# A change to a kernel

A Trainium2 kernel in Tile for eight cores. Each change is traced through the code before it is run; then its result is given, and at the end why.

## The reference

~~~python
import math
import jax, jax.numpy as jnp
from jax import lax
import numpy as np
D_MODEL = 1024
BATCH = 1
SEQ = 512
DEPTH = 1
N_Q_HEADS = 8
N_KV_HEADS = 2
HEAD_DIM = 64
ATTN_WIDTH = N_Q_HEADS * HEAD_DIM
WINDOW = 128
BLOCK = 128
CONV_WIDTH = D_MODEL - ATTN_WIDTH
CONV_K = 3
QKV_COLS = (N_Q_HEADS + 2 * N_KV_HEADS) * HEAD_DIM
IN_COLS = QKV_COLS + 3 * CONV_WIDTH
N_EXPERTS = 32
TOP_K = 4
D_FF = D_MODEL
SWIGLU_ALPHA = 1.702
SWIGLU_LIMIT = 7.0
MOE_BLOCK = 128
EPS = 1e-5
kernel_name = "hymba_conv_swa_sink_alibi_moe"
def rmsnorm(x, g):
    x32 = x.astype(jnp.float32)
    y = x32 * lax.rsqrt(jnp.mean(x32 * x32, axis=-1, keepdims=True) + EPS)
    return (y * g.astype(jnp.float32)).astype(x.dtype)
def alibi_slopes(n_heads):
    return jnp.exp2(-8.0 * jnp.arange(1, n_heads + 1, dtype=jnp.float32) / n_heads)
def sliding_window_attention(q, k, v, sinks):
    bsz, s_len = q.shape[0], q.shape[1]
    nb = s_len // BLOCK
    grp = N_Q_HEADS // N_KV_HEADS
    qb = q.reshape(bsz, nb, BLOCK, N_KV_HEADS, grp, HEAD_DIM)
    kb = k.reshape(bsz, nb, BLOCK, N_KV_HEADS, HEAD_DIM)
    vb = v.reshape(bsz, nb, BLOCK, N_KV_HEADS, HEAD_DIM)
    def band(t):
        prev = jnp.concatenate([jnp.zeros_like(t[:, :1]), t[:, :-1]], axis=1)
        return jnp.concatenate([prev, t], axis=2)
    kband, vband = band(kb), band(vb)
    scale = 1.0 / math.sqrt(HEAD_DIM)
    s = jnp.einsum('bnqhgd,bnshd->bnhgqs', qb, kband,
                   preferred_element_type=jnp.float32) * scale
    qi = jnp.arange(BLOCK)[:, None]
    kj = jnp.arange(2 * BLOCK)[None, :]
    dist = qi + BLOCK - kj
    kpos = jnp.arange(nb)[:, None, None] * BLOCK + kj[None] - BLOCK
    valid = (dist >= 0) & (dist < WINDOW) & (kpos >= 0)
    slopes = alibi_slopes(N_Q_HEADS).reshape(N_KV_HEADS, grp)
    s = s - slopes[:, :, None, None] * dist.astype(jnp.float32)
    s = jnp.where(valid[None, :, None, None], s, -jnp.inf)
    sink = sinks.astype(jnp.float32).reshape(N_KV_HEADS, grp)[None, None, :, :, None, None]
    sink = jnp.broadcast_to(sink, s.shape[:-1] + (1,))
    p = jax.nn.softmax(jnp.concatenate([s, sink], axis=-1), axis=-1)[..., :-1]
    o = jnp.einsum('bnhgqs,bnshd->bnqhgd', p.astype(v.dtype), vband)
    return o.reshape(bsz, s_len, ATTN_WIDTH)
def short_conv(b_gate, c_gate, x_in, conv_w):
    u = c_gate * x_in
    s_len = u.shape[1]
    u_pad = jnp.pad(u, ((0, 0), (CONV_K - 1, 0), (0, 0)))
    y = (conv_w[0] * u_pad[:, 0:s_len]
         + conv_w[1] * u_pad[:, 1:s_len + 1]
         + conv_w[2] * u_pad[:, 2:s_len + 2])
    return b_gate * y
def clamped_swiglu(hu):
    x_glu, x_lin = hu[..., :D_FF], hu[..., D_FF:]
    x_glu = jnp.minimum(x_glu, SWIGLU_LIMIT)
    x_lin = jnp.clip(x_lin, -SWIGLU_LIMIT, SWIGLU_LIMIT)
    return x_glu * jax.nn.sigmoid(SWIGLU_ALPHA * x_glu) * (x_lin + 1.0)
def moe(h, w_router, b_router, w1, b1, w2, b2):
    bsz, s_len, d = h.shape
    n_tok = bsz * s_len
    xt = h.reshape(n_tok, d)
    logits = (xt @ w_router + b_router).astype(jnp.float32)
    top_val, top_idx = lax.top_k(logits, TOP_K)
    gates = jax.nn.softmax(top_val, axis=-1).astype(h.dtype)
    nk = n_tok * TOP_K
    e_flat = top_idx.reshape(nk)
    tok_flat = jnp.arange(nk, dtype=jnp.int32) // TOP_K
    g_flat = gates.reshape(nk)
    order = jnp.argsort(e_flat)
    e_sorted, tok_sorted, g_sorted = e_flat[order], tok_flat[order], g_flat[order]
    counts = jnp.bincount(e_flat, length=N_EXPERTS)
    padded = (counts + MOE_BLOCK - 1) // MOE_BLOCK * MOE_BLOCK
    starts = jnp.cumsum(counts) - counts
    pstarts = jnp.cumsum(padded) - padded
    pends = pstarts + padded
    dest = pstarts[e_sorted] + (jnp.arange(nk, dtype=jnp.int32) - starts[e_sorted])
    n_rows = (nk + MOE_BLOCK - 1) // MOE_BLOCK * MOE_BLOCK + N_EXPERTS * MOE_BLOCK
    n_blocks = n_rows // MOE_BLOCK
    row_tok = jnp.full((n_rows,), n_tok, jnp.int32).at[dest].set(tok_sorted)
    row_gate = jnp.zeros((n_rows,), h.dtype).at[dest].set(g_sorted)
    blk_start = jnp.arange(n_blocks, dtype=jnp.int32) * MOE_BLOCK
    blk_expert = jnp.minimum(jnp.searchsorted(pends, blk_start, side='right'), N_EXPERTS - 1)
    x_pad = jnp.concatenate([xt, jnp.zeros((1, d), xt.dtype)], axis=0)
    x_rows = x_pad[row_tok].reshape(n_blocks, MOE_BLOCK, d)
    def expert_block(args):
        xb, e = args
        act = clamped_swiglu(xb @ w1[e] + b1[e])
        return act @ w2[e] + b2[e]
    y_rows = lax.map(expert_block, (x_rows, blk_expert)).reshape(n_rows, d)
    out = jax.ops.segment_sum(y_rows * row_gate[:, None], row_tok, num_segments=n_tok + 1)[:n_tok]
    return out.reshape(bsz, s_len, d)
def setup_float32(seed: int = 0) -> dict:
    key = jax.random.key(0)
    ks = jax.random.split(key, 16)
    f32 = jnp.float32
    nrm = lambda k, shape, scale: jax.random.normal(k, shape, f32) * scale
    return {
        'x': nrm(ks[0], (BATCH, SEQ, D_MODEL), 1.0),
        'g_mix': 1.0 + nrm(ks[1], (DEPTH, D_MODEL), 0.02),
        'w_in': nrm(ks[2], (DEPTH, D_MODEL, IN_COLS), D_MODEL ** -0.5),
        'conv_w': nrm(ks[3], (DEPTH, CONV_K, CONV_WIDTH), CONV_K ** -0.5),
        'sinks': nrm(ks[4], (DEPTH, N_Q_HEADS), 0.5),
        'g_attn_out': 1.0 + nrm(ks[5], (DEPTH, ATTN_WIDTH), 0.02),
        'g_conv_out': 1.0 + nrm(ks[6], (DEPTH, CONV_WIDTH), 0.02),
        'w_out': nrm(ks[7], (DEPTH, D_MODEL, D_MODEL), D_MODEL ** -0.5),
        'g_ffn': 1.0 + nrm(ks[8], (DEPTH, D_MODEL), 0.02),
        'w_router': nrm(ks[9], (DEPTH, D_MODEL, N_EXPERTS), D_MODEL ** -0.5),
        'b_router': nrm(ks[10], (DEPTH, N_EXPERTS), 0.01),
        'w1': nrm(ks[11], (DEPTH, N_EXPERTS, D_MODEL, 2 * D_FF), D_MODEL ** -0.5),
        'b1': nrm(ks[12], (DEPTH, N_EXPERTS, 2 * D_FF), 0.02),
        'w2': nrm(ks[13], (DEPTH, N_EXPERTS, D_FF, D_MODEL), D_FF ** -0.5),
        'b2': nrm(ks[14], (DEPTH, N_EXPERTS, D_MODEL), 0.02),
        'g_final': 1.0 + nrm(ks[15], (D_MODEL,), 0.02),
    }
def reference_float32(x, g_mix, w_in, conv_w, sinks, g_attn_out, g_conv_out, w_out,
              g_ffn, w_router, b_router, w1, b1, w2, b2, g_final):
    bsz, s_len, _ = x.shape
    split_at = [ATTN_WIDTH, ATTN_WIDTH + N_KV_HEADS * HEAD_DIM, QKV_COLS,
                QKV_COLS + CONV_WIDTH, QKV_COLS + 2 * CONV_WIDTH]
    for l in range(DEPTH):
        h = rmsnorm(x, g_mix[l])
        p = h @ w_in[l]
        q, k, v, b_gate, c_gate, x_in = jnp.split(p, split_at, axis=-1)
        q = q.reshape(bsz, s_len, N_Q_HEADS, HEAD_DIM)
        k = k.reshape(bsz, s_len, N_KV_HEADS, HEAD_DIM)
        v = v.reshape(bsz, s_len, N_KV_HEADS, HEAD_DIM)
        attn = sliding_window_attention(q, k, v, sinks[l])
        conv = short_conv(b_gate, c_gate, x_in, conv_w[l])
        mix = jnp.concatenate([rmsnorm(attn, g_attn_out[l]),
                               rmsnorm(conv, g_conv_out[l])], axis=-1)
        x = x + mix @ w_out[l]
        h = rmsnorm(x, g_ffn[l])
        x = x + moe(h, w_router[l], b_router[l], w1[l], b1[l], w2[l], b2[l])
    return rmsnorm(x, g_final)
_drawn_inputs = setup_float32
def setup_float32(seed=0):
    import zlib
    import numpy as np
    out = dict(_drawn_inputs(seed))
    spreads = {}
    factors = {'b1': 6.77, 'b2': 7.859, 'g_final': 2.865}
    for name, (base, spread) in spreads.items():
        noise = np.random.default_rng([zlib.crc32(name.encode()), seed]).standard_normal(out[name].shape)
        drawn = base * np.exp(spread * noise) if base else spread * noise
        out[name] = __import__('jax').numpy.asarray(drawn.astype(out[name].dtype))
    for name, factor in factors.items():
        out[name] = (out[name] * factor).astype(out[name].dtype)
    return out
def setup_inputs():
    return {k: jnp.asarray(v).astype(jnp.bfloat16) for k, v in setup_float32(0).items()}
def reference(**inputs):
    out = reference_float32(**{k: v.astype(jnp.float32) for k, v in inputs.items()})
    return jax.tree.map(lambda v: v.astype(jnp.bfloat16), out)
~~~

## The kernel

This version passes the check below. Parts that the changes do not touch are left out, as marked.

~~~python
import math
import numpy as np
# ... lines 3 to 8 stand in the diff
F32 = mybir.dt.float32
EPS = 1e-5
C = 96
ALL = [list(range(8))]
def input_shard_spec():
    ax = ("core_a", "core_b", "hbm")
    return {
        "sinks": (None, ax),
        "conv_w": (None, None, ax),
        "w1": (None, ax, None, None),
# ... lines 19 to 56 stand in the diff
        tc.sbuf_pool(name="w", bufs=10) as wpool,
        tc.sbuf_pool(name="d", bufs=2) as dp,
        tc.psum_pool(name="ps", bufs=1) as psp,
    ):
        def T(name, shape, dt=BF, p=pool, tag=None):
            return p.tile(list(shape), dt, name=name, tag=tag or name)
        cnt = [0]
        def P(tag, shape, dt=F32):
            cnt[0] += 1
            return psp.tile(list(shape), dt, name=f"p{cnt[0]}", tag=f"b{tag}")
# ... lines 67 to 71 left out
        G = T("G", [64, 32])
        mkp = T("mkp", [128, 7, 4])
        Gm = T("Gm", [128, 4, 4])
        rs = T("rs", [128, 4, 1024])
        fo = T("fo", [128, 512])
        fin = hall[:].rearrange("p a (b f) -> p (a b) f", b=2)
        with tc.collective(
# ... lines 79 to 110 stand in the diff
                    r0 = hh * 512 + cc0 * 64
                    nc.sync.dma_start(
# ... lines 113 to 257 stand in the diff
                nc.vector.tensor_tensor_reduce(
                    out=sb[:, n, j0:256], in0=ps[:, j0:256], in1=bia[:, j0:256], scale=0.125, scalar=snk[:, 0:1],
# ... lines 260 to 313 stand in the diff
            pC = P(3, [128, 512])
            for c in range(8):
                for rr, pp in ((0, pA), (1, pC)):
                    for hh in range(2):
                        nc.tensor.matmul(
                            pp[64 * hh:64 * hh + 64, :], lhsT=mx[64 * rr:64 * rr + 64, c, :],
                            rhs=wo[64 * rr:64 * rr + 64, c, 512 * hh:512 * hh + 512], start=(c == 0), stop=(c == 7))
                if c == 2:
                    psq = P(4, [128, 2])
                    for hh in range(2):
                        for c_ in range(8):
# ... lines 325 to 330 stand in the diff
            nc.scalar.activation(xc[:], pC[:], AF.Copy, scale=rac[:, 1:2])
            nc.vector.scalar_tensor_tensor(out=x1[:], in0=pA[:], scalar=rac[:, 0:1], in1=xo[:], op0=ALU.mult, op1=ALU.add)
            nc.vector.tensor_tensor(out=x1[:], in0=x1[:], in1=xc[:], op=ALU.add)
            s2 = T("s2", [128, 1], F32)
            nc.scalar.activation(junk[:, 0:512], x1[:], AF.Square, accum_out=s2[:])
# ... lines 336 to 346 left out
            def send_h(hh):
                i = cc.remote_dma_broadcast_einops(
                    hall[:, :, 512 * hh:512 * hh + 512], h_own[64 * hh:64 * hh + 64, :], remote_sem=cc.sems[1 + hh],
                    repeat="R (a q) f -> S (R q) a f", sizes={"a": 4, "q": 16})
                cc.wait_inc(cc.sems[1 + hh], i, acquire=[hall[:, :, 512 * hh:512 * hh + 512]])
            send_h(0)
            pl = P(6, [64, 32])
            for j in range(8):
                hh, jj = divmod(j, 4)
                nc.tensor.matmul(pl[:], lhsT=x1T[:, jj, 64 * hh:64 * hh + 64], rhs=wrf[:, j, :], start=(j == 0), stop=(j == 7))
            lg = T("lg", [64, 32], F32)
            nc.vector.scalar_tensor_tensor(out=lg[:], in0=pl[:], scalar=r2[0:64, 0:1], in1=brb[:], op0=ALU.mult, op1=ALU.add)
            m8 = T("m8", [64, 8], F32)
            nc.vector.max(out=m8[:], in_=lg[:])
            nc.vector.tensor_scalar(out=M[:], in0=lg[:], scalar1=m8[:, 3:4], scalar2=None, op0=ALU.is_ge)
            i = cc.remote_dma_broadcast_einops(
# ... lines 363 to 368 stand in the diff
            nc.scalar.activation(eg[:], lg[:], AF.Exp, bias=nm0[:, 0:1])
            tiny2 = T("tiny2", [64, 1], F32)
            nc.scalar.activation(tiny2[:], eg[:, 0:1], AF.Sigmoid)
            em = T("em", [64, 32], F32)
# ... lines 373 to 378 left out
            i = cc.remote_dma_broadcast_einops(
                Gm[:], G[:], remote_sem=cc.sems[4], rearrange="R (a q) (S e) -> S (R q) a e", sizes={"a": 4, "q": 16})
            cc.wait_inc(cc.sems[4], i, acquire=[Gm[:]])
            mk = mkp[:, 3:7, :]
            pc = P(7, [128, 4, 4])
            nc.tensor.matmul(pc[:], lhsT=upp, rhs=mk, start=True, stop=False)
            for a in range(1, 4):
                nc.tensor.matmul(pc[:], lhsT=ones[:], rhs=mkp[:, 3 - a:7 - a, :], start=False, stop=(a == 3))
            pos = T("pos", [128, 4, 4], F32)
# ... lines 388 to 393 stand in the diff
                    nc.vector.tensor_scalar(out=p_[:, a, :], in0=iota, scalar1=pos[:, a, e:e + 1], scalar2=None, op0=ALU.is_equal)
                Pe[e] = p_
            def build_g(e, bank):
                pg = T("pg", [128, 4, C], BF, dp)
                for a in range(4):
                    nc.vector.tensor_scalar(out=pg[:, a, :], in0=iota, scalar1=pos[:, a, e:e + 1], scalar2=Gf[:, a, e:e + 1], op0=ALU.is_equal, op1=ALU.mult)
                pt = P(bank, [C, 4, 128], BF)
                for a in range(4):
                    nc.tensor.transpose(pt[:, a, :], pg[:, a, :], idb)
                g_ = T(f"PGT{e}", [C, 4, 128])
                nc.scalar.activation(g_[:], pt[:], AF.Copy)
                PGT[e] = g_
            def gather(e):
                xg = T("xg", [128, 8, C], BF, dp)
                for half in range(2):
                    pg = P((0, 7)[half], [128, 4, C])
                    for kk in range(4):
                        k = half * 4 + kk
                        for a in range(4):
                            nc.tensor.matmul(pg[:, kk, :], lhsT=hall[:, a, k * 128:k * 128 + 128], rhs=Pe[e][:, a, :], start=(a == 0), stop=(a == 3))
                    if half:
                        nc.scalar.activation(xg[:, 4:8], pg[:], AF.Copy)
                    else:
# ... lines 417 to 423 stand in the diff
                    ph = P(1 + hb[0] % 3, [128, 4, C])
                    for q in range(4):
# ... lines 426 to 436 stand in the diff
                        b = e * 16 + 2 * ci + jj
# ... lines 438 to 444 stand in the diff
            def ffn2(e, aT, c0, w, bank, split=False):
                py = P(bank, [C, w])
                n, o = divmod(c0, 512)
                for f in range(8):
                    nc.tensor.matmul(py[:], lhsT=aT[:, f, :], rhs=W2[e, n][:, f, o:o + w], start=(f == 0), stop=(f == 7))
                if n:
                    nc.vector.tensor_copy(out=ysb[0:C, e, c0:c0 + w], in_=py[:])
                else:
# ... lines 453 to 477 stand in the diff
                ks = [P(4 + a, [128, w]) for a in range(4)]
                for a in range(4):
                    for f in range(3):
                        nc.tensor.matmul(ks[a][:], lhsT=PGT[f][:, a, :], rhs=ysb[0:C, f, c0:c0 + w], start=(f == 0), stop=False)
                return ks
            def finish(pi, ks):
                c0, w = pieces[pi]
                for a in range(4):
                    nc.tensor.matmul(ks[a][:], lhsT=PGT[3][:, a, :], rhs=ysb[0:C, 3, c0:c0 + w], start=False, stop=True)
                    dst = part[:, a, c0:c0 + w]
# ... lines 488 to 491 left out
                i = cc.remote_dma_broadcast_einops(
                    rs[:, :, c0:c0 + w], part[:, :, c0:c0 + w], remote_sem=cc.sems[5 + pi], rearrange="R (S q) a f -> S (R q) a f")
                cc.wait_inc(cc.sems[5 + pi], i, acquire=[rs[:, :, c0:c0 + w]])
            pzz = {}
            def reduce(pi):
                c0, w = pieces[pi]
                hh, o = divmod(c0, 512)
# ... lines 499 to 521 left out
            reduce(2)
            nc.tensor.matmul(pzs[:], lhsT=pairf[:], rhs=s3[:, 1:2], start=False, stop=True)
            m3 = T("m3_", [128, 1], F32)
            nc.vector.tensor_scalar(out=m3[:], in0=pzs[:], scalar1=1.0 / 1024, scalar2=EPS, op0=ALU.mult, op1=ALU.add)
# ... lines 526 to 533 stand in the diff
                in_=fin[64 * hh:64 * hh + 64])
~~~

## The check

Each version is built for the chip and then run in the instruction-level simulator with its race detector on. The run must end, and the outputs must be finite and agree with the reference within bounds. A version can fail by a data race, a semaphore race, a deadlock, NaN or inf, wrong values, a read of memory that it has not written, or a refusal by the build. The simulator fills memory that was never written with NaN and refuses most reads of bytes that still belong to an earlier tile. Tile gives a tile its slot at its first write; tiles of one tag take their slots in the order in which the code first writes them, while other ready work may be reordered; a deadlock over slots is found when the kernel is built.

## Change 1, to the kernel above

~~~diff
--- before.py
+++ after.py
@@ -3,6 +3,7 @@
 import ml_dtypes
 import concourse.bass as bass
 from concourse import mybir
+from concourse import libnrt
 AF = mybir.ActivationFunctionType
 ALU = mybir.AluOpType
 BF = mybir.dt.bfloat16
@@ -19,38 +20,16 @@
         "b1": (None, ax, None),
         "w2": (None, ax, None, None),
     }
-def _consts():
-    p = np.arange(128)
-    ident = np.eye(128)
-    upper = (p[:, None] <= p[None, :]).astype(np.float32)
-    pair = ((p[:, None] % 64) == (p[None, :] % 64)).astype(np.float32)
-    m = np.arange(64)
-    sel = np.zeros((128, 4, 64))
-    for a in range(4):
-        sel[:, a, :] = (m[None, :] // 16 == a) & (m[None, :] % 16 == p[:, None] % 16)
-    iota = np.broadcast_to(np.arange(1, C + 1), (128, C))
-    mask2 = np.stack([p < 64, p >= 64], 1)
-    t = np.concatenate([upper, pair, sel.reshape(128, 256), iota, mask2], 1)
-    return ident.astype(ml_dtypes.bfloat16), t.astype(ml_dtypes.bfloat16)
-def _bias():
-    qi = np.arange(128)[:, None]
-    kj = np.arange(256)[None, :]
-    dist = qi + 128 - kj
-    ok = (dist >= 0) & (dist < 128)
-    out = np.zeros((8, 128, 256), np.float32)
+def _slopes():
+    t = np.zeros((8, 128), np.float32)
     for h in range(8):
-        slope = 2.0 ** (-(h + 1.0))
-        out[h] = np.where(ok, -8.0 * slope * dist, -1e30)
-    return out.reshape(1024, 256)
+        t[h] = -8.0 * 2.0 ** (-(h + 1.0))
+    return t.reshape(1024, 1)
 def kernel(tc, ins, outs):
     nc = tc.nc
     x, w_in, w_out = ins["x"], ins["w_in"], ins["w_out"]
     w1, w2 = ins["w1"], ins["w2"]
-    ident_np, con_np = _consts()
-    itab = nc.inline_tensor(ident_np, "itab")
-    ctab = nc.inline_tensor(con_np, "ctab")
-    btab = nc.inline_tensor(_bias(), "btab")
-    CW = 512 + C + 2
+    stab = nc.inline_tensor(_slopes(), "stab")
     SYNC = mybir.DependencyInfo(mybir.DependencyClass.Sync, mybir.DependencyReason.DATA)
     with (
         tc.sbuf_pool(name="k", bufs=1) as pool,
@@ -79,32 +58,33 @@
             replica_groups=ALL,
             shared_outs=[mx[:], hall[:], mkp[:], Gm[:], rs[:]],
             sems=9,
-        ) as cc:
+        ) as cc, tc.manual_schedule():
             sp = nc.sync.partition_id()
             q64 = sp * 64
             kvo = (sp >> 2) * 64
-            ident = T("ident", [128, 128])
-            nc.scalar.dma_start(out=ident[:], in_=itab[:, :])
             xs = T("xs", [128, 4, 1024], BF, tag="xs")
+            vt = T("vt", [32, 128])
+            nc.vector.memset(vt[:], 0.0)
+            vt2 = T("vt2", [96, 128])
             for t in range(4):
                 nc.sync.dma_start(out=xs[:, t, :], in_=x[0, t * 128:(t + 1) * 128, :])
-            vt = T("vt", [96, 128])
-            nc.vector.memset(vt[:], 0.0)
-            nc.scalar.dma_start(out=vt[0:8, :], in_=ins["g_mix"][0].rearrange("(k p) -> k p", p=128))
-            nc.scalar.dma_start(out=vt[8:16, 0:64], in_=ins["g_attn_out"][0].rearrange("(k p) -> k p", p=64))
-            nc.scalar.dma_start(out=vt[8:16, 64:128], in_=ins["g_conv_out"][0].rearrange("(k p) -> k p", p=64))
-            nc.scalar.dma_start(out=vt[16:19, 64:128], in_=ins["conv_w"][0])
-            nc.scalar.dma_start(out=vt[19:27, :], in_=ins["g_ffn"][0].rearrange("(k p) -> k p", p=128))
-            nc.scalar.dma_start(out=vt[27:91, :], in_=ins["b1"][0].rearrange("e (j p) -> (e j) p", p=128))
+                if t == 0:
+                    nc.sync.dma_start(out=vt[0:8, :], in_=ins["g_mix"][0].rearrange("(k p) -> k p", p=128))
+                    nc.sync.dma_start(out=vt[8:11, 64:128], in_=ins["conv_w"][0])
             wi = T("wi", [128, 3, 8, 128])
             wv = w_in[0].rearrange("(k p) c -> p k c", p=128)
+            slope = T("slope", [128, 1], F32)
+            snk_b = T("snk_b", [128, 1])
             for g, (o0, o1) in enumerate(((q64, 1280 + q64), (512 + kvo, 1792 + q64), (640 + kvo, 768 + q64))):
                 nc.sync.dma_start(out=wi[:, g, :, 0:64], in_=wv[:, :, bass.ds(o0, 64)])
                 nc.sync.dma_start(out=wi[:, g, :, 64:128], in_=wv[:, :, bass.ds(o1, 64)])
-            bia = T("bia", [128, 256], F32)
-            nc.sync.dma_start(out=bia[:], in_=btab[bass.ds(sp * 128, 128), :])
-            snk_b = T("snk_b", [128, 1])
-            nc.sync.dma_start(out=snk_b[:], in_=ins["sinks"][0:1, :].to_broadcast([128, 1]))
+                if g == 0:
+                    nc.sync.dma_start(out=slope[:], in_=stab[bass.ds(sp * 128, 128), :])
+                    nc.sync.dma_start(out=snk_b[:], in_=ins["sinks"][0:1, :].to_broadcast([128, 1]))
+            nc.sync.dma_start(out=vt2[0:8, 0:64], in_=ins["g_attn_out"][0].rearrange("(k p) -> k p", p=64))
+            nc.sync.dma_start(out=vt2[0:8, 64:128], in_=ins["g_conv_out"][0].rearrange("(k p) -> k p", p=64))
+            nc.sync.dma_start(out=vt2[8:16, :], in_=ins["g_ffn"][0].rearrange("(k p) -> k p", p=128))
+            nc.sync.dma_start(out=vt2[16:80, :], in_=ins["b1"][0].rearrange("e (j p) -> (e j) p", p=128))
             wo = T("wo", [128, 8, 1024], BF, tag="big")
             for cc0 in (0, 4):
                 for hh in range(2):
@@ -113,145 +93,188 @@
                         out=wo[hh * 64:hh * 64 + 64, cc0:cc0 + 4],
                         in_=w_out[0, r0:r0 + 256, :].rearrange("(c p) f -> p c f", p=64),
                     )
-            con = T("con", [128, CW])
-            nc.sync.dma_start(out=con[:], in_=ctab[:, :])
             xo = T("xo", [128, 512])
             gfb = T("gfb", [128, 512])
             gfin = T("gfin", [128, 512])
+            wr = T("wr", [128, 8, 32])
+            nc.sync.dma_start(out=wr[:], in_=ins["w_router"][0].rearrange("(k p) e -> p k e", p=128))
             for hh in range(2):
                 cs = slice(hh * 512, hh * 512 + 512)
                 rsl = slice(hh * 64, hh * 64 + 64)
                 nc.sync.dma_start(out=xo[rsl, :], in_=x[0, bass.ds(q64, 64), cs])
                 nc.sync.dma_start(out=gfb[rsl, :], in_=ins["g_ffn"][0:1, cs].to_broadcast([64, 512]))
-            wr = T("wr", [128, 8, 32])
-            nc.sync.dma_start(out=wr[:], in_=ins["w_router"][0].rearrange("(k p) e -> p k e", p=128))
             brb = T("brb", [64, 32])
             nc.sync.dma_start(out=brb[:], in_=ins["b_router"][0:1, :].to_broadcast([64, 32]))
             b2 = T("b2", [32, 1024])
-            wdma = []
-            def wload(dst, src):
-                i = nc.sync.dma_start(out=dst, in_=src)
-                if len(wdma) >= 4:
-                    tc.add_manual_dep(i.ins, wdma[-4].ins.name, SYNC, reason="pace")
-                wdma.append(i)
-            W1, W2 = {}, {}
-            for e in range(4):
-                for ci in range(4):
-                    w = wpool.tile([128, 8, 2, 256], BF, name=f"w1_{e}_{ci}", tag="w")
-                    for g in range(2):
-                        c0 = g * 1024 + ci * 256
-                        for kh in range(2):
-                            wload(w[:, 4 * kh:4 * kh + 4, g, :],
-                                  w1[0, e, kh * 512:kh * 512 + 512, c0:c0 + 256].rearrange("(k p) f -> p k f", p=128))
-                    W1[e, ci] = w
-                for n in range(2):
-                    w = wpool.tile([128, 8, 512], BF, name=f"w2_{e}_{n}", tag="w")
-                    if e == 3 and n == 1:
-                        for ch in range(2):
+            wdma, todo, W1, W2 = [], [], {}, {}
+            def plan():
+                for e in range(4):
+                    for ci in range(4):
+                        W1[e, ci] = w = wpool.tile([128, 8, 2, 256], BF, name=f"w1_{e}_{ci}", tag="w")
+                        for g in range(2):
+                            c0 = g * 1024 + ci * 256
                             for kh in range(2):
-                                c0 = ch * 256
-                                wload(w[:, 4 * kh:4 * kh + 4, c0:c0 + 256],
-                                      w2[0, e, kh * 512:kh * 512 + 512, 512 + c0:768 + c0].rearrange("(k p) f -> p k f", p=128))
-                    else:
-                        for g in range(4):
-                            wload(w[:, 2 * g:2 * g + 2, :],
-                                  w2[0, e, g * 256:g * 256 + 256, n * 512:n * 512 + 512].rearrange("(k p) f -> p k f", p=128))
-                    W2[e, n] = w
-                if e == 0:
-                    for hh in range(2):
-                        cs = slice(hh * 512, hh * 512 + 512)
-                        nc.sync.dma_start(out=gfin[hh * 64:hh * 64 + 64, :], in_=ins["g_final"][cs].unsqueeze(0).to_broadcast([64, 512]))
-                    nc.sync.dma_start(out=b2[:], in_=ins["b2"][0])
-            idb = ident[:]
-            upp = con[:, 0:128]
-            sel = con[:, 256:512].rearrange("p (a m) -> p a m", a=4)
-            iota = con[:, 512:512 + C]
-            mask2 = con[:, 512 + C:514 + C]
+                                yield (w[:, 4 * kh:4 * kh + 4, g, :],
+                                       w1[0, e, kh * 512:kh * 512 + 512, c0:c0 + 256].rearrange("(k p) f -> p k f", p=128))
+                    for n in range(2):
+                        W2[e, n] = w = wpool.tile([128, 8, 512], BF, name=f"w2_{e}_{n}", tag="w")
+                        if e == 3 and n == 1:
+                            for ch in range(2):
+                                for kh in range(2):
+                                    c0 = ch * 256
+                                    yield (w[:, 4 * kh:4 * kh + 4, c0:c0 + 256],
+                                           w2[0, e, kh * 512:kh * 512 + 512, 512 + c0:768 + c0].rearrange("(k p) f -> p k f", p=128))
+                        else:
+                            for g in range(4):
+                                yield (w[:, 2 * g:2 * g + 2, :],
+                                       w2[0, e, g * 256:g * 256 + 256, n * 512:n * 512 + 512].rearrange("(k p) f -> p k f", p=128))
+            pieces_left = plan()
+            def push(n, after=None):
+                for _ in range(n):
+                    nxt = next(pieces_left, None)
+                    if nxt is None:
+                        return
+                    i = nc.sync.dma_start(out=nxt[0], in_=nxt[1])
+                    if len(wdma) >= 4:
+                        tc.add_manual_dep(i.ins, wdma[-4].ins.name, SYNC, reason="pace")
+                    if after is not None:
+                        tc.add_manual_dep(i.ins, after.ins.name, SYNC, reason="turn")
+                        after = None
+                    wdma.append(i)
+            tiny = T("tiny", [128, 1], F32)
+            mhalf = T("mhalf", [128, 2], F32)
+            nc.gpsimd.memset(mhalf[:], -0.5)
+            nc.scalar.activation(tiny[:], mhalf[:, 0:1], AF.Exp)
             warm = T("warm", [128, 512])
             nc.gpsimd.memset(warm[:], 0.0)
+            dif = T("dif", [128, 128], F32)
+            nc.gpsimd.iota(dif[:], pattern=[[-1, 128]], base=0, channel_multiplier=1, allow_small_or_imprecise_dtypes=True)
+            idb = T("ident", [128, 128])
+            idf = T("idf", [128, 128], F32)
+            nc.vector.tensor_scalar(out=idb[:], in0=dif[:], scalar1=0.0, scalar2=None, op0=ALU.is_equal)
+            ident = idb
+            idb = idb[:]
+            nc.vector.tensor_scalar(out=idf[:], in0=dif[:], scalar1=0.0, scalar2=None, op0=ALU.is_equal)
+            upp_t = T("upp", [128, 128])
+            nc.vector.tensor_scalar(out=upp_t[:], in0=dif[:], scalar1=0.0, scalar2=None, op0=ALU.is_le)
+            upp = upp_t[:]
+            pairf = T("pairf", [128, 128], F32)
+            for o in (0, 64):
+                nc.vector.tensor_tensor(out=pairf[:, o:o + 64], in0=idf[:, 0:64], in1=idf[:, 64:128], op=ALU.add)
+            s16 = T("s16", [128, 16], F32)
+            nc.vector.tensor_reduce(out=s16[:], in_=idf[:].rearrange("p (r q) -> p q r", q=16), axis=mybir.AxisListType.X, op=ALU.add)
+            dist = T("dist", [128, 256], F32)
+            nc.gpsimd.iota(dist[:], pattern=[[-1, 256]], base=128, channel_multiplier=1, allow_small_or_imprecise_dtypes=True)
+            bia = T("bia", [128, 256], F32)
+            pen = T("pen", [128, 256], F32)
+            nc.vector.tensor_scalar(out=pen[:], in0=dist[:], scalar1=0.0, scalar2=-1e30, op0=ALU.is_lt, op1=ALU.mult)
+            nc.vector.tensor_scalar(out=bia[:], in0=dist[:], scalar1=128.0, scalar2=-1e30, op0=ALU.is_ge, op1=ALU.mult)
+            nc.vector.tensor_tensor(out=pen[:], in0=pen[:], in1=bia[:], op=ALU.add)
+            iot = T("iot", [128, C])
+            nc.gpsimd.iota(iot[:], pattern=[[1, C]], base=1, channel_multiplier=0, allow_small_or_imprecise_dtypes=True)
+            iota = iot[:]
+            upad = T("upad", [128, 514])
+            nc.gpsimd.memset(upad[64:128, 0:2], 0.0)
+            def late_consts():
+                nc.gpsimd.memset(ones[:], 1.0)
+                nc.gpsimd.memset(mkp[:, 0:3, :], 0.0)
+                nc.gpsimd.memset(msk2[:], 0.0)
+                nc.gpsimd.memset(msk2[0:64, 0:1], 1.0)
+                nc.gpsimd.memset(msk2[64:128, 1:2], 1.0)
+                nc.gpsimd.memset(selt[:], 0.0)
+                nc.gpsimd.memset(s3[:], 0.0)
+                for a in range(4):
+                    nc.gpsimd.tensor_copy(out=selt[:, a, 16 * a:16 * a + 16], in_=s16[:])
             ones = T("ones", [128, 128])
-            nc.gpsimd.memset(ones[:], 1.0)
-            nc.gpsimd.memset(mkp[:, 0:3, :], 0.0)
-            mhalf = T("mhalf", [128, 2], F32)
-            nc.gpsimd.memset(mhalf[:], -0.5)
-            idf = T("idf", [128, 128], F32)
-            nc.gpsimd.tensor_copy(out=idf[:], in_=idb)
-            tiny = T("tiny", [128, 1], F32)
-            nc.scalar.activation(tiny[:], mhalf[:, 0:1], AF.Exp)
-            pw = P(7, [128, 512])
-            for _ in range(7):
-                nc.tensor.matmul(pw[:], lhsT=warm[:, 0:128], rhs=warm[:], start=True, stop=True)
+            msk2 = T("msk2", [128, 2])
+            mask2 = msk2[:]
+            selt = T("selt", [128, 4, 64])
+            sel = selt[:]
+            s3 = T("s3", [128, 2], F32)
+            def heat(n, bank=7):
+                pw = P(bank, [128, 512])
+                for _ in range(n):
+                    nc.tensor.matmul(pw[:], lhsT=warm[:, 0:128], rhs=warm[:], start=True, stop=True)
+            heat(6)
+            vec1 = T("vec1", [128, 32], F32)
             vec = T("vec", [128, 96], F32)
             vecb = T("vecb", [128, 8])
             b1p = T("b1p", [128, 64], F32)
             snk = T("snk", [128, 1], F32)
             dg = T("dg", [128, 3, 64])
-            def vectors():
-                pv = P(7, [128, 96], BF)
-                nc.tensor.transpose(pv[:], vt[:], idb[0:96, 0:96])
-                nc.vector.tensor_copy(out=vec[:], in_=pv[:])
-                nc.vector.tensor_copy(out=vecb[:], in_=vec[:, 0:8])
             def pow_half(name, m, n, width=1):
                 r = T(name + "r", [n, width], F32)
                 nc.gpsimd.tensor_tensor(out=r[:], in0=m, in1=mhalf[0:n, 0:width], op=ALU.pow)
                 return r
             qkv = T("qkv", [128, 3, 512])
-            upad = T("upad", [128, 514])
-            nc.gpsimd.memset(upad[64:128, 0:2], 0.0)
             vn = T("vn", [128, 4, 64])
             sb = T("sb", [128, 4, 257], F32)
             ssq = T("ssq", [128, 4], F32)
             junk = T("junk", [128, 1024])
             xT = T("xT", [128, 8, 512], BF, tag="xT")
-            pts = []
-            for t in range(4):
+            xn = {}
+            def norm_a(t):
                 nc.scalar.activation(junk[:], xs[:, t, :], AF.Square, accum_out=ssq[:, t:t + 1])
                 m = T(f"m{t}", [128, 1], F32)
                 nc.gpsimd.tensor_scalar(out=m[:], in0=ssq[:, t:t + 1], scalar1=1.0 / 1024, scalar2=EPS, op0=ALU.mult, op1=ALU.add)
                 r = pow_half(f"r{t}", m[:], 128)
-                xn = T("xn", [128, 1024], BF, dp)
-                nc.vector.tensor_scalar(out=xn[:], in0=xs[:, t, :], scalar1=r[:, 0:1], scalar2=None, op0=ALU.mult)
+                xn[t] = T("xn", [128, 1024], BF, dp)
+                nc.vector.tensor_scalar(out=xn[t][:], in0=xs[:, t, :], scalar1=r[:, 0:1], scalar2=None, op0=ALU.mult)
+            def norm_b(t):
                 for half in range(2):
                     pt = P((2 * t + half) % 4, [128, 4, 128], BF)
                     for k in range(4):
                         kk = half * 4 + k
-                        nc.tensor.transpose(pt[:, k, :], xn[:, kk * 128:(kk + 1) * 128], idb)
+                        nc.tensor.transpose(pt[:, k, :], xn[t][:, kk * 128:(kk + 1) * 128], idb)
                     dst = xT[:, half * 4:half * 4 + 4, t * 128:(t + 1) * 128]
                     if half == 0:
                         nc.scalar.activation(dst, pt[:], AF.Copy)
                     else:
                         nc.vector.tensor_copy(out=dst, in_=pt[:])
-                if t == 0:
-                    vectors()
-            pgs = []
-            for g in range(3):
-                nc.vector.tensor_tensor(out=wi[:, g], in0=wi[:, g], in1=vecb[:].unsqueeze(2).to_broadcast([128, 8, 128]), op=ALU.mult)
-                pa = P(4 + g, [128, 512])
-                for th in range(2):
-                    for k in range(8):
-                        nc.tensor.matmul(pa[:, th * 256:th * 256 + 256], lhsT=wi[:, g, k, :], rhs=xT[:, k, th * 256:th * 256 + 256], start=(k == 0), stop=(k == 7))
-                if g == 1:
-                    nc.vector.tensor_copy(out=qkv[:, g, :], in_=pa[:])
-                else:
-                    nc.scalar.activation(qkv[:, g, :], pa[:], AF.Copy)
-                if g == 0:
-                    nc.vector.tensor_copy(out=snk[:], in_=snk_b[:])
-                    for n in range(4):
-                        nc.gpsimd.tensor_copy(out=sb[:, n, 256:257], in_=snk[:])
-                    for k in range(3):
-                        nc.gpsimd.tensor_scalar(out=dg[64:128, k, :], in0=ident[64:128, 64:128], scalar1=vec[64:128, 16 + k:17 + k], scalar2=None, op0=ALU.mult)
+            def fold(g, eng):
+                eng.tensor_tensor(out=wi[:, g], in0=wi[:, g], in1=vecb[:].unsqueeze(2).to_broadcast([128, 8, 128]), op=ALU.mult)
+            def gemm(g, th):
+                for k in range(8):
+                    nc.tensor.matmul(pg3[g][:, th * 256:th * 256 + 256], lhsT=wi[:, g, k, :], rhs=xT[:, k, th * 256:th * 256 + 256], start=(k == 0), stop=(k == 7))
+            norm_a(0)
+            pv = P(6, [128, 32], BF)
+            nc.tensor.transpose(pv[:], vt[:], idb[0:32, 0:32])
+            nc.vector.tensor_copy(out=vec1[:], in_=pv[:])
+            nc.vector.tensor_copy(out=vecb[:], in_=vec1[:, 0:8])
+            norm_a(1)
+            norm_b(0)
+            norm_a(2)
+            norm_b(1)
+            norm_a(3)
+            norm_b(2)
+            fold(0, nc.vector)
+            norm_b(3)
+            fold(1, nc.gpsimd)
+            nc.vector.tensor_copy(out=snk[:], in_=snk_b[:])
+            nc.vector.scalar_tensor_tensor(out=bia[:], in0=dist[:], scalar=slope[:, 0:1], in1=pen[:], op0=ALU.mult, op1=ALU.add)
+            for k in range(3):
+                nc.gpsimd.tensor_scalar(out=dg[64:128, k, :], in0=ident[64:128, 64:128], scalar1=vec1[64:128, 8 + k:9 + k], scalar2=None, op0=ALU.mult)
+            nc.gpsimd.tensor_copy(out=sb[:, :, 256:257], in_=snk[:].unsqueeze(1).to_broadcast([128, 4, 1]))
+            pg3 = [P(4 + g, [128, 512]) for g in range(3)]
+            gemm(0, 0)
+            gemm(0, 1)
+            nc.scalar.activation(qkv[:, 0, :], pg3[0][:], AF.Copy)
+            fold(2, nc.vector)
+            gemm(1, 0)
+            gemm(1, 1)
+            nc.vector.tensor_copy(out=qkv[:, 1, :], in_=pg3[1][:])
+            gemm(2, 0)
             hi = slice(64, 128)
-            pes, dens, pss = [], [], []
+            pss = [P(0, [128, 2, 256]), P(1, [128, 2, 256])]
             for n in range(4):
                 s0, s1 = n * 128, n * 128 + 128
                 j0 = 128 if n == 0 else 0
                 k0 = s0 if n == 0 else s0 - 128
-                if n % 2 == 0:
-                    pss.append(P(n // 2, [128, 2, 256]))
-                ps = pss[-1][:, n % 2]
-                nc.tensor.matmul(ps[:, j0:256], lhsT=qkv[0:64, 0, s0:s1], rhs=qkv[0:64, 1, k0:s1], start=True, stop=True)
-            nc.vector.tensor_tensor(out=upad[hi, 2:514], in0=qkv[hi, 0, :], in1=qkv[hi, 1, :], op=ALU.mult)
-            for n in range(4):
+                nc.tensor.matmul(pss[n // 2][:, n % 2, j0:256], lhsT=qkv[0:64, 0, s0:s1], rhs=qkv[0:64, 1, k0:s1], start=True, stop=True)
+            gemm(2, 1)
+            nc.gpsimd.tensor_tensor(out=upad[hi, 2:514], in0=qkv[hi, 0, :], in1=qkv[hi, 1, :], op=ALU.mult)
+            pes, dens, pTs, pns = {}, {}, {}, {}
+            def soft_a(n):
                 j0 = 128 if n == 0 else 0
                 ps = pss[n // 2][:, n % 2]
                 mm = T(f"mm{n}", [128, 1], F32)
@@ -260,54 +283,67 @@
                     op0=ALU.add, op1=ALU.max, accum_out=mm[:])
                 nm = T(f"nm{n}", [128, 1], F32)
                 nc.vector.tensor_scalar(out=nm[:], in0=mm[:], scalar1=-1.0, scalar2=None, op0=ALU.mult)
-                pe = T(f"pe{n}", [128, 257], F32)
-                den = T(f"den{n}", [128, 1], F32)
-                nc.scalar.activation(pe[:, j0:257], sb[:, n, j0:257], AF.Exp, bias=nm[:, 0:1], accum_out=den[:])
-                pes.append(pe)
-                dens.append(den)
-            py = P(4, [128, 512])
-            for k in range(3):
-                nc.tensor.matmul(py[hi, :], lhsT=dg[hi, k, :], rhs=upad[hi, k:k + 512], start=(k == 0), stop=(k == 2))
+                pes[n] = T(f"pe{n}", [128, 257], F32)
+                dens[n] = T(f"den{n}", [128, 1], F32)
+                nc.scalar.activation(pes[n][:, j0:257], sb[:, n, j0:257], AF.Exp, bias=nm[:, 0:1], accum_out=dens[n][:])
+            def soft_b(n):
+                j0 = 128 if n == 0 else 0
+                rden = T(f"rden{n}", [128, 1], F32)
+                nc.vector.reciprocal(out=rden[:], in_=dens[n][:])
+                pns[n] = T("pn", [128, 256], BF, dp)
+                nc.vector.tensor_scalar(out=pns[n][:, j0:256], in0=pes[n][:, j0:256], scalar1=rden[:, 0:1], scalar2=None, op0=ALU.mult)
+            def soft_c(n):
+                j0 = 128 if n == 0 else 0
+                pp = P((3, 7, 5, 0)[n], [128, 256], BF)
+                for j in ([1] if n == 0 else [0, 1]):
+                    nc.tensor.transpose(pp[:, j * 128:j * 128 + 128], pns[n][:, j * 128:j * 128 + 128], idb)
+                pTs[n] = T(f"pT{n}", [128, 256])
+                if n >= 2:
+                    nc.vector.tensor_copy(out=pTs[n][:, j0:256], in_=pp[:, j0:256])
+                else:
+                    nc.scalar.activation(pTs[n][:, j0:256], pp[:, j0:256], AF.Copy)
+            soft_a(0)
+            soft_a(1)
+            nc.scalar.activation(qkv[:, 2, :], pg3[2][:], AF.Copy)
+            soft_b(0)
+            soft_a(2)
             po = P(2, [128, 4, 64], BF)
             for n in range(4):
                 nc.tensor.transpose(po[:, n, :], qkv[0:64, 2, n * 128:n * 128 + 128], idb[0:64, 0:64])
             nc.scalar.activation(vn[:], po[:], AF.Copy)
-            pps, pTs = [], []
-            for n in range(4):
-                j0 = 128 if n == 0 else 0
-                rden = T(f"rden{n}", [128, 1], F32)
-                nc.vector.reciprocal(out=rden[:], in_=dens[n][:])
-                pn = T("pn", [128, 256], BF, dp)
-                nc.vector.tensor_scalar(out=pn[:, j0:256], in0=pes[n][:, j0:256], scalar1=rden[:, 0:1], scalar2=None, op0=ALU.mult)
-                pp = P((3, 7, 5, 0)[n], [128, 256], BF)
-                for j in ([1] if n == 0 else [0, 1]):
-                    nc.tensor.transpose(pp[:, j * 128:j * 128 + 128], pn[:, j * 128:j * 128 + 128], idb)
-                pT = T(f"pT{n}", [128, 256])
-                if n % 2:
-                    nc.vector.tensor_copy(out=pT[:, j0:256], in_=pp[:, j0:256])
-                else:
-                    nc.scalar.activation(pT[:, j0:256], pp[:, j0:256], AF.Copy)
-                pTs.append(pT)
+            py = P(4, [128, 512])
+            for k in range(3):
+                nc.tensor.matmul(py[hi, :], lhsT=dg[hi, k, :], rhs=upad[hi, k:k + 512], start=(k == 0), stop=(k == 2))
+            soft_b(1)
+            soft_a(3)
+            soft_c(0)
+            soft_c(1)
+            soft_b(2)
             nc.vector.tensor_tensor(out=mix[hi, :], in0=py[hi, :], in1=qkv[hi, 2, :], op=ALU.mult)
+            soft_b(3)
+            soft_c(2)
+            soft_c(3)
             pq = P(1, [64, 512])
             for n in range(4):
                 js = [1] if n == 0 else [0, 1]
                 for j in js:
                     nc.tensor.matmul(pq[:, n * 128:n * 128 + 128], lhsT=vn[:, n - 1 + j, :], rhs=pTs[n][:, j * 128:j * 128 + 128], start=(j == js[0]), stop=(j == 1))
             nc.scalar.activation(mix[0:64, :], pq[:], AF.Copy)
+            push(5)
             i = cc.remote_dma_broadcast_einops(mx[:], mix[:].rearrange("p (s t) -> p s t", s=8), remote_sem=cc.sems[0], rearrange="R p S t -> S p R t")
+            push(11, cc.last_trigger)
             cc.wait_inc(cc.sems[0], i, acquire=[mx[:]])
+            pv2 = P(6, [128, 96], BF)
+            nc.tensor.transpose(pv2[:], vt2[:], idb[0:96, 0:96])
+            nc.vector.tensor_copy(out=vec[:], in_=pv2[:])
+            heat(7)
             for c in range(8):
                 if c % 3 == 2:
-                    nc.scalar.activation(wo[:, c], wo[:, c], AF.Copy, scale=vec[:, 8 + c:9 + c])
+                    nc.scalar.activation(wo[:, c], wo[:, c], AF.Copy, scale=vec[:, c:c + 1])
                 else:
-                    nc.vector.tensor_scalar(out=wo[:, c], in0=wo[:, c], scalar1=vec[:, 8 + c:9 + c], scalar2=None, op0=ALU.mult)
-            wrf = T("wrf", [128, 8, 32], F32)
-            nc.vector.tensor_tensor(
-                out=wrf[:], in0=wr[:], in1=vec[:, 19:27].unsqueeze(2).to_broadcast([128, 8, 32]), op=ALU.mult)
-            pairf = T("pairf", [128, 128], F32)
-            nc.gpsimd.tensor_copy(out=pairf[:], in_=con[:, 128:256])
-            nc.gpsimd.tensor_scalar(out=b1p[:], in0=vec[:, 27:91], scalar1=1.0, scalar2=None, op0=ALU.add)
+                    nc.vector.tensor_scalar(out=wo[:, c], in0=wo[:, c], scalar1=vec[:, c:c + 1], scalar2=None, op0=ALU.mult)
+            late_consts()
+            nc.gpsimd.tensor_scalar(out=b1p[:], in0=vec[:, 16:80], scalar1=1.0, scalar2=None, op0=ALU.add)
             sq = T("sq", [128, 8, 64])
             nc.scalar.activation(sq[:], mx[:], AF.Square)
             pA = P(2, [128, 512])
@@ -325,6 +361,9 @@
                             nc.tensor.matmul(psq[64 * hh:64 * hh + 64, :], lhsT=sq[:, c_, :], rhs=mask2, start=(c_ == 0), stop=(c_ == 7))
             sq2 = T("sq2", [128, 2], F32)
             nc.vector.tensor_scalar(out=sq2[:], in0=psq[:], scalar1=1.0 / 512, scalar2=EPS, op0=ALU.mult, op1=ALU.add)
+            wrf = T("wrf", [128, 8, 32], F32)
+            nc.vector.tensor_tensor(
+                out=wrf[:], in0=wr[:], in1=vec[:, 8:16].unsqueeze(2).to_broadcast([128, 8, 32]), op=ALU.mult)
             rac = pow_half("rac", sq2[:], 128, 2)
             x1 = T("x1", [128, 512], F32)
             xc = T("xc", [128, 512], F32)
@@ -363,6 +402,11 @@
                 mkp[:, 3:7, :], M[:], remote_sem=cc.sems[3], rearrange="R (a q) (S e) -> S (R q) a e", sizes={"a": 4, "q": 16})
             cc.wait_inc(cc.sems[3], i, acquire=[mkp[:, 3:7, :]])
             send_h(1)
+            push(24, cc.last_trigger)
+            for hh in range(2):
+                cs = slice(hh * 512, hh * 512 + 512)
+                nc.sync.dma_start(out=gfin[hh * 64:hh * 64 + 64, :], in_=ins["g_final"][cs].unsqueeze(0).to_broadcast([64, 512]))
+            nc.sync.dma_start(out=b2[:], in_=ins["b2"][0])
             nm0 = T("nm0", [64, 1], F32)
             nc.vector.tensor_scalar(out=nm0[:], in0=m8[:, 0:1], scalar1=-1.0, scalar2=None, op0=ALU.mult)
             eg = T("eg", [64, 32], F32)
@@ -388,6 +432,7 @@
             nc.vector.tensor_tensor(out=pos[:], in0=pc[:], in1=mk, op=ALU.mult)
             Pe, PGT = {}, {}
             Gf = T("Gf", [128, 4, 4], F32)
+            GT = T("GT", [32, 64])
             def build_p(e):
                 p_ = T("Pe", [128, 4, C], BF, dp)
                 for a in range(4):
@@ -417,7 +462,7 @@
                         nc.vector.tensor_copy(out=xg[:, 0:4], in_=pg[:])
                 return xg
             hb = [0]
-            def ffn1(e, xg):
+            def ffn1(e, xg, extra=()):
                 aT = T("aT", [128, 8, C], BF, dp)
                 for ci in range(4):
                     hb[0] += 1
@@ -426,11 +471,12 @@
                         g, jj = divmod(q, 2)
                         for k in range(8):
                             nc.tensor.matmul(ph[:, q, :], lhsT=W1[e, ci][:, k, g, jj * 128:jj * 128 + 128], rhs=xg[:, k, :], start=(k == 0), stop=(k == 7))
+                    push(4)
                     gl = T("gl", [128, 2, C], F32, dp)
                     ln = T("ln", [128, 2, C], F32, dp)
                     for jj in range(2):
                         b = e * 16 + 2 * ci + jj
-                        nc.vector.tensor_scalar(out=gl[:, jj], in0=ph[:, jj], scalar1=vec[:, 27 + b:28 + b], scalar2=7.0, op0=ALU.add, op1=ALU.min)
+                        nc.vector.tensor_scalar(out=gl[:, jj], in0=ph[:, jj], scalar1=vec[:, 16 + b:17 + b], scalar2=7.0, op0=ALU.add, op1=ALU.min)
                     sg = T("sg", [128, 2, C], F32, dp)
                     nc.scalar.activation(sg[:], gl[:], AF.Sigmoid, scale=1.702)
                     for jj in range(2):
@@ -438,7 +484,14 @@
                         nc.vector.tensor_scalar(out=ln[:, jj], in0=ph[:, 2 + jj], scalar1=b1p[:, b + 8:b + 9], scalar2=8.0, op0=ALU.add, op1=ALU.min)
                     nc.vector.scalar_tensor_tensor(out=ln[:], in0=ln[:], scalar=-6.0, in1=gl[:], op0=ALU.max, op1=ALU.mult)
                     nc.gpsimd.tensor_tensor(out=aT[:, 2 * ci:2 * ci + 2, :], in0=ln[:], in1=sg[:], op=ALU.mult)
+                    for f in extra[ci:ci + 1]:
+                        f()
                 return aT
+            def gates():
+                nc.vector.tensor_copy(out=Gf[:], in_=Gm[:])
+                pgt = P(6, [32, 64], BF)
+                nc.tensor.transpose(pgt[:], G[:], idb[0:64, 0:64])
+                nc.vector.tensor_copy(out=GT[:], in_=pgt[:])
             accp = T("accp", [128, 4, 1024], BF, tag="big")
             part = accp
             ysb = T("ysb", [128, 4, 1024], BF, tag="xs")
@@ -453,25 +506,18 @@
                     nc.scalar.activation(ysb[0:C, e, c0:c0 + w], py[:], AF.Copy)
             build_p(0)
             xg = gather(0)
-            for e in range(3):
-                aT = ffn1(e, xg)
-                build_p(e + 1)
-                xg = gather(e + 1)
-                if e == 0:
-                    nc.vector.tensor_copy(out=Gf[:], in_=Gm[:])
-                    pgt = P(6, [32, 64], BF)
-                    nc.tensor.transpose(pgt[:], G[:], idb[0:64, 0:64])
-                    GT = T("GT", [32, 64])
-                    nc.vector.tensor_copy(out=GT[:], in_=pgt[:])
-                build_g(e, 6)
-                for n in range(2):
-                    ffn2(e, aT, n * 512, 512, 4 + n)
-            aT = ffn1(3, xg)
-            build_g(3, 0)
+            for e in range(4):
+                ex = [lambda e=e: build_p(e + 1) if e < 3 else None,
+                      lambda e=e: gates() if e == 0 else None,
+                      lambda e=e: build_g(e, 6)]
+                aT = ffn1(e, xg, ex)
+                if e < 3:
+                    xg = gather(e + 1)
+                    for n in range(2):
+                        ffn2(e, aT, n * 512, 512, 4 + n)
+                        push(4)
             x2 = T("x2", [128, 512], F32)
             xg2 = T("xg2", [128, 512], F32)
-            s3 = T("s3", [128, 2], F32)
-            nc.gpsimd.memset(s3[:], 0.0)
             pieces = [(0, 512), (512, 256), (768, 256)]
             def comb(pi):
                 c0, w = pieces[pi]
@@ -526,8 +572,24 @@
             r3 = pow_half("r3_", m3[:], 128)
             nc.scalar.activation(fo[:, 0:256], xg2[:, 0:256], AF.Copy, scale=r3[:, 0:1])
             nc.vector.tensor_scalar(out=fo[:, 256:512], in0=xg2[:, 256:512], scalar1=r3[:, 0:1], scalar2=None, op0=ALU.mult)
-            i = cc.remote_dma_broadcast_einops(fin, fo[:], remote_sem=cc.sems[8], repeat="R p f -> S p R f")
-            cc.wait_inc(cc.sems[8], i, acquire=[fin])
+            masks = []
+            for r in range(8):
+                a0, a1 = (libnrt.logical_to_physical_core_id(v, 0) for v in (r, 0))
+                masks.append(libnrt.get_dma_mask_from_physical(a0, a1))
+            for arm in tc.SwitchCoreId([mybir.EngineType.Pool], n=128):
+                r = arm.logical % 8
+                base = arm.logical - r
+                tgt = libnrt.CoreAddress.from_physical(libnrt.logical_to_physical_core_id(base, arm.node_id_4))
+                cc.remote_dma(
+                    fin[:, r, :], fo[:], remote_sem=cc.sems[8], pid=tgt.pnc, routing_id=arm.pa.rid,
+                    dma_engine_mask=libnrt.get_dma_mask_from_physical(
+                        int(arm) % 128, libnrt.logical_to_physical_core_id(base, arm.node_id_4)))
+                if r == 0:
+                    total = sum(
+                        libnrt.get_dma_mask_from_physical(
+                            libnrt.logical_to_physical_core_id(base + v, arm.node_id_4), int(arm) % 128).bit_count()
+                        for v in range(8))
+                    cc.wait_inc(cc.sems[8], total, acquire=[fin])
         for hh in range(2):
             nc.sync.dma_start(
                 out=outs[0][0, :, hh * 512:hh * 512 + 512].rearrange("(r t) f -> t r f", t=64),
~~~

### Trace

1. Hunks in the diff's order.
 - The import of `libnrt` is added.
 - `_consts` and `_bias` go. `_slopes` gives `stab` [1024, 1].
 - `tc.manual_schedule()` joins the collective. `vt` shrinks to [32, 128], a new `vt2` is [96, 128], and input DMAs are reordered on sync.
 - `con` is dropped. Weight loads become a generator drained by `push(n)`, tag "w", 10 slots.
 - Constants are built on chip: `idb`, `idf`, `upp_t`, `pairf`, `s16`, `dist`, `pen`, `bia`, `iot`, `msk2`, `selt`.
 - Norm, projection and softmax are split into functions over banks 0 to 7. `pv` and `pv2` use bank 6, `heat` bank 7.
 - `vec` indices shift: 8+c to c, 19:27 to 8:16, 27 to 16.
 - `wrf` moves later. `push(24)`, `gfin` and `b2` loads come after `send_h(1)`.
 - `ffn1` takes `extra`. `build_g(3)` uses bank 6. `GT` and `s3` are created earlier.
 - The last broadcast becomes per-core `remote_dma` to one core.

2. `stab` and bias. Row h·128+p holds -8·2^-(h+1), and `slope` loads rows sp·128 to sp·128+127. `dist` is 128 + p - j, from `pattern=[[-1, 256]], base=128, channel_multiplier=1`. `pen` is -1e30 where dist < 0, plus -1e30 where dist >= 128. Then `scalar1`-style use in `scalar=slope[:, 0:1]` gives dist·slope + pen. For p=0, j=128: 0. For p=0, j=0: dist 128, masked. For p=127, j=255: dist 0. This agrees with the removed table to within a negligible term on masked entries. `pen` reads `bia` before `bia` is rewritten, and Tile tracks both accesses.

3. Other constants. `dif` is p - j, so `is_equal` 0 is the identity and `is_le` 0 is p <= j, the old `upper`. `pairf` adds `idf[:, 0:64]` and `idf[:, 64:128]`, one where p%64 equals the column; both inputs start at partition 0, so the quadrant warning for two SBUF inputs is not met. `s16` sums identity columns r·16+q over r, one where p%16 = q. Copied to `selt[:, a, 16a:16a+16]` after a zero memset, it equals the old `sel`. `iot` counts 1 to 96, exact in bf16. All values match.

4. First vector block. `nc.vector.memset(vt[:], 0.0)` covers all 32 rows, then rows 0:8 and 8:11 are loaded. The transpose reads `vt[:]` with `idb[0:32, 0:32]`. Conv taps land at `vec1[64:128, 8+k]`, which `dg` uses. Every byte read was written.

5. Second vector block. The question is who writes each row of `vt2`. `vt2 = T("vt2", [96, 128])` has no memset after it. The DMAs are:
 - `vt2[0:8, 0:64]` and `vt2[0:8, 64:128]`: rows 0 to 7 complete (512/64 = 8 each).
 - `vt2[8:16, :]`: g_ffn, 8 rows of 128.
 - `vt2[16:80, :]`: b1, 4 experts of 2048 values, 64 rows.
 
 Rows 80 to 95 have no writer. The removed version had rows 91 to 95 of `vt` in the same position, filled by its memset; the new memset names only `vt`.

6. Does anything read those rows? `nc.tensor.transpose(pv2[:], vt2[:], idb[0:96, 0:96])` takes all 96 partitions, so rows 80 to 95 are an operand. Does another printed line fill them first? `late_consts` touches `ones`, `mkp`, `msk2`, `selt`, `s3`, and comes after the transpose anyway. `vt2` has its own tag, so no earlier tile under that tag wrote its slot. The left-out lines 67 to 71 precede the creation of `vt2`, and the region from creation to transpose is printed in the diff. Nothing closes this.

7. What follows from it. The Trainium skill's TensorE page describes a transpose as a matmul of the data with the identity. Taken as arithmetic, out[j, i] sums vt2[p, j]·I[p, i] over p, and a NaN row times zero is NaN, so all 96 columns would be spoiled. If values are moved uncast, only `pv2[:, 80:96]` is NaN, and `nc.vector.tensor_copy(out=vec[:], in_=pv2[:])` copies it into `vec[:, 80:96]`, which no later line uses (largest index 16 + 63 = 79). Either way the transpose itself reads SBUF that was never written.

8. Weight slots. Pushes 5 + 11 + 24 = 40 pieces are 10 tiles at 4 pieces each, filling 10 slots: all six of expert 0 and `W1[1, 0..3]`. In `ffn1(0)`, ci=0, `push(4)` stands after the matmuls on tile 0, so tile 10 takes its slot with the reader already emitted. ci=3 gives tile 13 the slot of tile 3; `ffn2` n=0 and 1 give tiles 14 and 15 those of 4 and 5. Middle trip e=1: tiles 6 to 9 are read, then 16 to 19 are pushed. At e=2 the last 8 tiles are due but only two remain after 22 (88 pieces), so 96 is reached at ci=1 and `push` returns on None. Every `W1[e, ci]` and `W2[e, n]` key exists before use, since expert 3 begins at tile 18. The pace waits refer to earlier DMAs, so no cycle appears.

9. Fixed order and rotating tiles. `xn` has two slots: a(0), a(1), b(0), a(2), b(1), a(3), b(2), b(3), so each third user follows its slot's last reader. `pn`: b(0), b(1), c(0), c(1), b(2), b(3), c(2), c(3), likewise. Banks: `pp` for n=3 takes bank 0 after `soft_a(1)`, `pq` takes bank 1 after `soft_a(3)`, `pv2` takes bank 6 after the copy of `pg3[2]`, and `build_g(3, 6)` is emptied before `ks` in bank 6. No wait points to a later line. In bank 6, `gemm(2, 1)` clears bits only after the group of `gemm(2, 0)` has finished, and its data stays, as the skill's PSUM page states.

10. Final send. Each arm writes `fin[:, r, :]` on the base core, and only r=0 waits on `cc.sems[8]` with the summed engine count. `fin` is a view of `hall`, so other cores' last DMA reads bytes already written. Core 0's gathers from `hall` precede its `part` sends, which the other cores need before `fo`, so the overwrite is ordered. Which core's output is compared is not printed.

11. Forecast. The unwritten rows 80 to 95 of `vt2` are certain on every schedule and are met at `pv2`, well before the final exchange. The likeliest report is a read of memory never written; a report of NaN is the alternative, and a pass would need the unused columns to go unnoticed.

Verdict before the run: it reads memory that it has not written, or goes out of bounds (chance of passing: 10 in 100).

### Result

The version produced NaN or inf.

~~~text
concourse.bass_interp.WorkerFailure: Worker process crashed during simulation: 1 (exit code 1), 2 (exit code 1), 3 (exit code 1), 4 (exit code 1), 5 (exit code 1), 6 (exit code 1), 7 (exit code 1), 8 (exit code 1)
Worker 1 raised bass_rust.NonfiniteError: p23_473 has 2048 nan elements, 16.666666666666664%
(The other workers' errors are in this exception's `raised`, and on stderr.)
~~~

## Trying a fix

Steps 5 to 7 found this fault. `p23_473` is the twenty-third printed `P` call, `pv2` [128, 96]; its 2048 NaN are 128 partitions times the 16 columns 80 to 95, or 16.67%. A repair can write rows 80 to 95 of `vt2` before its transpose, as `vt`'s memset does.

~~~diff
--- before.py
+++ after.py
@@ -67,4 +67,5 @@
             nc.vector.memset(vt[:], 0.0)
             vt2 = T("vt2", [96, 128])
+            nc.vector.memset(vt2[:], 0.0)
             for t in range(4):
                 nc.sync.dma_start(out=xs[:, t, :], in_=x[0, t * 128:(t + 1) * 128, :])
~~~

The memset writes all 96 rows, the four DMAs then overwrite rows 0 to 79, and rows 80 to 95 stay zero, so `pv2` is finite. It stands before those DMAs on a queue with no earlier wait on them, and adds no tile or count. The remaining risk is a fault behind this one, chiefly in the arms of the final send, which the run did not reach. Chance of passing: 84 in 100.

The patched version passed the check.

The run confirms the cause: with every row of `vt2` written, the check passes; the patched version was not run on a chip. The patch cures the fault for the check. It keeps the split of the staging tile, and gives up only that the four DMAs into `vt2` now wait for one more Vector write. The pass also answers the doubt, raised before this run, about the arms of the final send.

## Why change 1 failed

The deciding rule is the check's: memory never written holds NaN. The run shows that a value moved from it by a transpose counts as nonfinite in the destination tile `pv2`, which `nc.vector.tensor_copy(out=vec[:], in_=pv2[:])` reads whole, even though the largest column of `vec` that is read is 79. Before the change, one memset of the whole 96-row `vt` covered the rows that no DMA filled.

On a chip. Only the checker objects to this; by the code and the pages no harm to the result on a chip follows (not run).

The trace in hindsight. Steps 5 and 6 decided it and hold.

Step 11 is false in "The likeliest report is a read of memory never written": the report was `NonfiniteError`, which the step held only as the alternative.

Step 8 is false in "the last 8 tiles are due": at e=2 there are six push calls, and only two tiles, 22 and 23, remain.

Step 7 left two branches open. Its second branch holds in the simulator; the first would have spoiled all 12288 elements.

Step 10 is false in "only r=0 waits on `cc.sems[8]`": `cc.wait_inc` in that arm only announces the count and holds nothing, and it is the reads of `fin` after the join that wait. The step also relied on the reduction, whose lines are partly left out. The patched version passed with the final send unchanged, so no second fault showed.

To carry over. When a zero-filled staging tile is split in two, check which half keeps the memset, and compare the rows that the DMAs write with the rows that the transpose reads, padding rows that no one uses included.
